# A change to a kernel

A Trainium2 kernel in raw Bass. Each change is traced through the code before it is run; then its result is given, and at the end why.

## The inputs

From the reference program:

~~~python
D_MODEL = 1024
BATCH = 1
SEQ = 256
DEPTH = 1
D_MIX = 2 * D_MODEL
EPS = 1e-6
NEG_INF = -1e30
ATT_WIDTH = D_MIX // 4
ATT_HEAD_DIM = 64
ATT_HEADS = ATT_WIDTH // ATT_HEAD_DIM
MOBA_BLOCK = 256
MOBA_TOPK = 3
MOBA_Q_CHUNK = 32
SSM_WIDTH = D_MIX // 2
SSM_HEAD_DIM = 64
SSM_HEADS = SSM_WIDTH // SSM_HEAD_DIM
SSM_GROUPS = 2
SSM_STATE = 128
SSM_CONV = 4
SSM_CHUNK = 128
SSM_CONV_DIM = SSM_WIDTH + 2 * SSM_GROUPS * SSM_STATE
MLSTM_WIDTH = D_MIX // 4
MLSTM_HEAD_DIM = 128
MLSTM_HEADS = MLSTM_WIDTH // MLSTM_HEAD_DIM
MLSTM_CONV = 4
MLSTM_CHUNK = 128
FFN_HIDDEN = 11 * D_MODEL // 4
FFN_CONV = 3
PROJ_SIZES = (ATT_WIDTH, ATT_WIDTH, ATT_WIDTH,
              SSM_WIDTH, SSM_CONV_DIM, SSM_HEADS,
              2 * MLSTM_WIDTH, MLSTM_WIDTH, MLSTM_WIDTH,
              MLSTM_HEADS, MLSTM_HEADS)
P_IN = sum(PROJ_SIZES)
kernel_name = "hybrid_moba_ssd_mlstm_convglu"
~~~

The reference program's inputs, by name, type and shape:

~~~text
x: float32 [1, 256, 1024]
norm1_w: float32 [1, 1024]
w_in: float32 [1, 1024, 6168]
q_norm_w: float32 [1, 64]
k_norm_w: float32 [1, 64]
ssm_conv_w: float32 [1, 4, 1536]
ssm_conv_b: float32 [1, 1536]
ssm_dt_bias: float32 [1, 16]
ssm_a_log: float32 [1, 16]
ssm_d: float32 [1, 16]
ssm_norm_w: float32 [1, 1024]
mlstm_conv_w: float32 [1, 4, 1024]
mlstm_conv_b: float32 [1, 1024]
mlstm_i_bias: float32 [1, 4]
mlstm_f_bias: float32 [1, 4]
mlstm_norm_w: float32 [1, 512]
w_out: float32 [1, 2048, 1024]
norm2_w: float32 [1, 1024]
ffn_w_up: float32 [1, 1024, 5632]
ffn_conv_w: float32 [1, 3, 2816]
ffn_conv_b: float32 [1, 2816]
ffn_w_down: float32 [1, 2816, 1024]
~~~

## The kernel

This version passes the check below. Parts that the changes do not touch are left out, as marked.

~~~python
from contextlib import ExitStack
import concourse.bass as bass
from concourse import mybir
F32 = mybir.dt.float32
F32R = mybir.dt.float32r
ACT = mybir.ActivationFunctionType
ALU = mybir.AluOpType
AX = mybir.AxisListType
P = 128
EPS = 1e-6
NEG = -1e30
def columns(D, SH):
    AW, SW = D // 2, D
    MW = D // 2
# ... lines 15 to 21 left out
    GC = 512
    groups = [o_xbc, o_xbc + GC, o_xbc + 2 * GC, o_mqk, o_mqk + GC, o_mv, 0, AW, o_mo, 2 * AW, o_z, o_z + GC]
    return groups, o_dt, o_if
OUT_PAIRS = [0, 12, 14, 2, 4, 6, 8, 10]
def build(nc, A, out):
    _, T, D = A["x"].shape
    NT = T // P
    KD = D // P
    AW, DH = D // 2, 64
    AH = AW // DH
    SW = D
    SH, NG = SW // 64, 2
    MW = D // 2
    MH = MW // P
# ... lines 36 to 38 left out
    GC = 512
    SCALE_A = DH ** -0.5
    SCALE_M = float(P) ** -0.5
    VA = 132
    assert (T, D, SH, AH, MH) == (256, 1024, 16, 8, 4) and FC % 2 == 0 and FJ % 2 == 1
# ... lines 44 to 52 left out
    with ExitStack() as ctx:
        def sb(name, shape, dt=F32):
            return ctx.enter_context(nc.sbuf_tensor(name, shape, dt))
        def sem(name):
            return ctx.enter_context(nc.semaphore(name))
        x_pad = sb("x_pad", [P, NT, D + 1])
        x_sb = x_pad[:, :, 0:D]
        w_b = sb("w_b", [P, KD + NR * 2048])
        wraw = w_b[:, KD:].rearrange("p (r n) -> p r n", r=NR)
        n1 = w_b[:, 0:KD]
        whi = sb("whi", [P, NR, 2048], F32R)
        wlo = sb("wlo", [P, NR, 2048], F32R)
        hT = sb("hT", [P, KD, 2, T], F32R)
        hT_hi, hT_lo = hT[:, :, 0, :], hT[:, :, 1, :]
        mixT_hi = sb("mixT_hi", [P, 8, T], F32R)
        mixT_lo = sb("mixT_lo", [P, 8, T], F32R)
        xn = sb("xn", [P, NT, D])
        yT = xn[:, :, :].rearrange("p a n -> p (a n)").rearrange("p (c t) -> p c t", c=KD)
        stat = sb("stat", [P, 40])
        par = sb("par", [P, P + 4 * FC + 2 + 4 + KD])
        ident = sb("ident", [P, P])
        cmask = sb("cmask", [P, 384])
        ones = sb("ones", [P, P])
        gr = sb("gr", [P, 2, T])
        rbc = sb("rbc", [P, T])
        rdiag = sb("rdiag", [P, NT, P])
        expa = sb("expa", [16, 1])
        ld = sb("ld", [16, T])
        mrow = sb("mrow", [4, T])
        mstart = sb("mstart", [4, 1])
        cols = sb("cols", [P, 6 * 16 + 5 * 4])
        sums = sb("sums", [P, AH, 8])
        sums2 = sb("sums2", [P, 2, NT * AH])
        vaug = sb("vaug", [P, NT, MH, VA])
        mqkT = sb("mqkT", [P, 8, T])
        acc = sb("acc", [P, 2, 2, T])
        junk = acc[:, :, :, :].rearrange("p a b t -> p (a b t)")
        xbcT = sb("xbcT", [P, 12, T])
        qkT = xbcT
        v_att = xbcT[:, 8:12, :].rearrange("p c t -> p (c t)").rearrange("p (c n) -> p c n", c=NT)
        so_b = sb("so_b", [P, 1024])
        so = so_b[:, :].rearrange("p (c n) -> p c n", c=NT)
        rows_low = so_b[:, 0:T]
        seg_b = sb("seg_b", [P, 2048])
        seg = seg_b[:, :].rearrange("p (a h c l) -> p a c h l", a=2, c=NT, h=4)
        w24 = seg_b[:, 2 * P:2 * P + KD * 64].rearrange("p (q n) -> p q n", n=32)
        xdt_b = sb("xdt_b", [P, 2048])
        xdt = xdt_b[:, :].rearrange("p (c n) -> p c n", c=NT)
        pT = xdt_b[:, 0:4 * 384].rearrange("p (a n) -> p a n", a=4)
        r_u, r_e, r_v, r_l = (xdt_b[0:16, i * 512:(i + 1) * 512].rearrange("r (a t) -> r a t", a=2) for i in range(4))
        turned_b = xdt_b[:, 0:384]
        sz_b = sb("sz_b", [P, 2048])
        szT = sz_b[:, :].rearrange("p (c t) -> p c t", c=KD)
        qk_rows = sz_b[:, :].rearrange("p (i n) -> p i n", i=2)
# ... lines 107 to 116 stand in the diff
        w24_both = w24_b.rearrange("p (k n) -> p k n", k=KD)
# ... lines 118 to 124 stand in the diff
        cb_b = sb("cb_b", [P, 512])
        cbT = cb_b[:, :].rearrange("p (g c l) -> p g c l", g=NG, c=NT)
# ... lines 127 to 133 stand in the diff
        mx = [ctx.enter_context(nc.psum_tensor(f"mx{i}", [P, 1024], F32)) for i in range(2)]
        bank = [mx[0][:, 0:512], mx[0][:, 512:1024], mx[1][:, 0:512], mx[1][:, 512:1024]]
        def turned_home(c):
            return bank[c][:, 0:T] if c < 4 else pj[1][:, (c - 4) * T:(c - 3) * T]
        four_low, four = (m[:, :].rearrange("p (b x) -> p b x", b=2)[:, :, 0:2 * VA]
                          .rearrange("p b (h e) -> p b h e", e=VA)[:, :, :, 0:P + 1] for m in mx)
        def home2(c):
            return bank[c % 4][:, c // 4 * T:(c // 4 + 1) * T]
        y_home = (bank[2], bank[1], bank[2], bank[3])
        def four_of(ap):
            return ap.rearrange("p (b h) e -> p b h e", b=2)[:, :, :, 0:P + 1]
        C_DT, C_LD, C_DTE = (0, 16), (32, 48), 80
        C_G, C_ENM, C_WI = (96, 100), (104, 108), 112
        _, p_n2, p_scw, p_scb, p_mcw, p_mcb, p_mn, p_sn = 0, 8, 16, 64, 76, 108, 116, 120
        p_fcw, p_fcb, p_qn = P, P + 3 * FC, P + 4 * FC
        p_b3 = p_qn + 2
        p_D = p_b3 + 4
        bias3 = par[:, p_b3:p_b3 + 4]
        names = """x_in0 x_in1 par_in w24_in consts wdma0 wdma1 wdma2 hi_done lo_done lo_pool unit_done
# ... lines 153 to 161 stand in the diff
            x2_ps x2_ready ssq2 ms2 rt2 r2_ready rdiag_ready rbc_ps rbc_ready h2_ps h2_hi h2_lo gscaled
            low_copied summed gbase gtap gconv gact gprod ghi glo tail_added last_ps res_ready out_done""".split()
        s = type("Signals", (), {name: sem(name) for name in names})
        wdma = [s.wdma0, s.wdma1, s.wdma2]
        w0_in = [s.w0_in0, s.w0_in1, s.w0_in2, s.w0_in2]
        ld_rows = nc.dram_tensor("ld_rows", [1, SH * T], F32)
        m_rows_d = nc.dram_tensor("m_rows_d", [1, MH * T], F32)
        block = ctx.enter_context(nc.Block())
        def in_unit(u):
            return A["w_in"][(u - 1) * P:u * P, :]
        def out_unit(i):
# ... lines 173 to 197 left out
        def conv_home(u):
            return {3: mx[1], 4: mx[0], 5: pj[0], 7: mx[1], 9: pj[0]}.get(u, pj[1])
# ... lines 200 to 206 left out
        def tail_home(k):
            t, at, n = TAIL[k]
            return mx[t][:, at:at + n] if k < 3 else pj[k - 3][:, 0:n]
# ... lines 210 to 229 left out
        def _(sp):
            def slot_free(u):
                if not isinstance(u, int) or u >= NR:
                    lo_ready(sp, u - NR)
            def keep_rows():
                sp.wait_ge(s.rows_mx, 1)
                sp.dma_start(ld_rows.ap().rearrange("o (r t) -> (o r) t", t=T), ld[:, :]).then_inc(s.rows_kept, 16)
                sp.dma_start(m_rows_d.ap().rearrange("o (r t) -> (o r) t", t=T), mrow[:, :]).then_inc(s.rows_kept, 16)
            def spread_m():
                sp.wait_ge(s.rows_kept, 32)
                sp.dma_start(Wm_b[:, 0:1024], m_rows_d.ap().to_broadcast([P, MH * T])).then_inc(s.mb_spread, 16)
            def spread_ld(j):
                if j >= 2:
                    sp.wait_ge(s.y_ps, j - 1)
# ... lines 244 to 250 stand in the diff
            rows_jobs = {8: [(keep_rows, ())], 9: [(spread_m, ())], 10: [(spread_ld, (0,)), (spread_ld, (1,))],
                         15: [(spread_el, ())], 18: [(spread_ld, (2,))], 20: [(spread_ld, (3,))]}
            sp.dma_start(x_sb[:, 0, :], A["x"][0, 0:P, :]).then_inc(s.x_in0, 16)
            sp.dma_start(x_sb[:, 1, :], A["x"][0, P:T, :]).then_inc(s.x_in1, 16)
            sp.dma_start(w_b[:, 0:KD + 512], A["w0a"][:, :]).then_inc(s.w0_in0, 16)
            sp.dma_start(w_b[:, KD + 512:KD + 1024], A["w0b"][:, :]).then_inc(s.w0_in1, 16)
            sp.dma_start(w_b[:, KD + 1024:KD + 2048], A["w0c"][:, :]).then_inc(s.w0_in2, 16)
            sp.dma_start(w24, A["w24"].rearrange("p (q n) -> p q n", n=32)).then_inc(s.w24_in, 16)
            for u in range(1, U_OUT):
                slot_free(u)
                sp.dma_start(wraw[:, u % NR, :], in_unit(u)).then_inc(wdma[u % NR], 16)
                if u == 1:
                    sp.dma_start(par[:, :], A["par"][:, :]).then_inc(s.par_in, 16)
                for job, args in rows_jobs.get(u, []):
                    job(*args)
            for i in range(len(OUT_PAIRS)):
                slot_free(U_OUT + i)
                sp.dma_start(wraw[:, (U_OUT + i) % NR, :], out_unit(i)).then_inc(wdma[(U_OUT + i) % NR], 16)
            def load_up(u, slot, j, half):
                slot_free(u)
                sp.dma_start(wraw[:, slot, :], up_unit(j, half)).then_inc(wdma[slot], 16)
            def load_down(u, slot, j):
                slot_free(u)
                sp.dma_start(wraw[:, slot, :], down_unit(j)).then_inc(wdma[slot], 16)
# ... lines 275 to 279 left out
            with sp.Fori(0, FJ - 2) as m:
# ... lines 281 to 284 left out
            sp.wait_ge(s.res_ready, 2)
            sp.dma_start(out[0, 0:P, :], x_sb[:, 0, :]).then_inc(s.out_done, 16)
            for k in (2, 3, 4):
                t, at, n = TAIL[k]
                sp.wait_ge(s.res_ready, k + 1)
                sp.dma_start(out[0, P:T, at:at + n], x_sb[:, t, at:at + n]).then_inc(s.out_done, 16)
            sp.wait_ge(s.out_done, 16 * 4)
        NCONST = 10
        @block.gpsimd
        def _(pool):
# ... lines 295 to 304 left out
            const(pool.memset(vaug[:, :, :, P:VA], 1.0))
# ... lines 306 to 329 left out
            pool.wait_ge(s.w_exp, MH * NT)
            wv = Wm_b[:, 0:1024].rearrange("p (a t) -> p a t", t=P)
            pool.affine_select(out=wv, in_=wv, compare_op=ALU.is_ge, fill=0.0, base=0,
                               pattern=[[0, MH * NT], [1, P]], channel_multiplier=-1).then_inc(s.w_sel, 1)
# ... lines 334 to 345 left out
        def _(act):
            def split(u, slot=None, count=None):
# ... lines 348 to 352 left out
                nc.scalar.copy(whi[:, slot, :], wraw[:, slot, :]).then_inc(s.hi_done, 1)
# ... lines 354 to 375 left out
            def conv_low(u):
                act.wait_ge(s.unit_done, u + 1)
                if u >= 4:
                    act.wait_ge(s.conv_sum, u - 3)
                nc.scalar.copy(conv_half(u), part_of(conv_home(u), 1)).then_inc(s.conv_low, 1)
            def conv_base(g, b):
                if g:
                    act.wait_ge(s.conv_sum, 2 * g + b - 1)
# ... lines 384 to 390 left out
            def conv_act(g, b):
                act.wait_ge(s.conv_done, 2 * g + b + 1)
                c = (g - 3 if g >= 3 else g) * 4 + 2 * b
                nc.scalar.activation((mqkT if g >= 3 else xbcT)[:, c:c + 2, :], acc[:, b, :, :], ACT.Silu).then_inc(s.conv_act, 1)
            def rows_copy():
                act.wait_ge(s.small_ps, 1)
                nc.scalar.copy(rows_low[0:16, :], bank[0][32:48, 0:T]).then_inc(s.rows_copied, 1)
                nc.scalar.copy(rows_low[64:80, :], bank[0][96:112, 0:T]).then_inc(s.rows_copied, 1)
# ... lines 399 to 405 left out
            def rows_softplus():
                act.wait_ge(s.par_in, 16)
                act.wait_ge(s.rows_abs, 1)
                nc.scalar.activation(r_e, r_e, ACT.Exp, scale=-1.0).then_inc(s.rows_e, 1)
                nc.scalar.activation(expa[:, :], bias3[0:16, 3:4], ACT.Exp).then_inc(s.expa_r, 1)
                act.wait_ge(s.rows_v, 1)
                nc.scalar.activation(r_l, r_v, ACT.Ln).then_inc(s.rows_l, 1)
            def rows_exps():
                act.wait_ge(s.rows_mx, 1)
                nc.scalar.activation(r_dec[:, 0:P], ld[:, 0:P], ACT.Exp, bias=ld[:, P - 1:P], scale=-1.0).then_inc(s.rows_ex, 1)
                for c, row in enumerate((32, 64)):
                    nc.scalar.activation(turned_b[row:row + 4, 2 * P:3 * P], r_enm[:, c * P:(c + 1) * P], ACT.Exp,
                                         scale=-1.0).then_inc(s.rows_ex, 1)
                nc.scalar.activation(turned_b[64:68, P:T], mrow[:, P:T], ACT.Exp, bias=mstart[:, 0:1], scale=-1.0).then_inc(s.rows_ex, 1)
                nc.scalar.copy(turned_b[32:48, 0:T], ld[:, :]).then_inc(s.rows_ex, 1)
                nc.scalar.copy(turned_b[96:100, 0:T], r_g).then_inc(s.rows_ex, 1)
            def w_exp():
                act.wait_ge(s.mb_spread, 16)
                act.wait_ge(s.cols_ready, 6)
                for h in range(MH):
                    for c in range(NT):
                        nc.scalar.activation(Wm[:, h, c, :], Wm[:, h, c, :], ACT.Exp, scale=-1.0,
                                             bias=cols[:, C_G[c] + h:C_G[c] + h + 1]).then_inc(s.w_exp, 1)
# ... lines 429 to 441 stand in the diff
                    for h in range(4):
                        nc.scalar.activation(seg[:, j % 2, c, h, :], seg[:, j % 2, c, h, :], ACT.Exp,
                                             bias=cols[:, C_LD[c] + 4 * j + h:C_LD[c] + 4 * j + h + 1]).then_inc(s.seg_exp, 1)
            def mv_copy():
# ... lines 446 to 454 stand in the diff
            def qk_square(g):
                group_computed(g)
                nc.scalar.activation(qk_rows[:, g - G_AQ, :], pj[g % 2][:, :], ACT.Square).then_inc(s.qk_sq, 1)
            def qk_root(i):
                act.wait_ge(s.qk_ms, i + 1)
                r = sums2[:, i, :]
                nc.scalar.activation(r, r, ACT.Sqrt).then_inc(s.qk_rt, 1)
            def qk_evac(i):
                act.wait_ge(s.qkT_ps, i + 1)
                nc.scalar.activation(qkT[:, 4 * i:4 * i + 4, :], mx[0][:, :].rearrange("p (c t) -> p c t", c=4), ACT.Copy,
                                     scale=par[:, p_qn + i:p_qn + i + 1]).then_inc(s.qk_normed, 1)
            def av_copy():
                group_computed(G_AV)
                nc.scalar.copy(v_att, pj[G_AV % 2][:, :].rearrange("p (c n) -> p c n", c=NT)).then_inc(s.av_ready, 1)
# ... lines 469 to 473 left out
            def exp_table():
                nc.scalar.preload_act_table(ACT.Exp)
            def z_low(i):
                act.wait_ge(s.unit_done, U_Z + i + 1)
                nc.scalar.copy(szT[:, 2 * i:2 * i + 2, :], high(i % 2, 1)).then_inc(s.z_low, 1)
# ... lines 479 to 481 left out
            def p_exp(h):
                act.wait_ge(s.p_masked, h + 1)
                for t, (a, b) in enumerate(((0, P), (P, 384))):
                    nc.scalar.activation(pr[h][:, a:b], pr[h][:, a:b], ACT.Exp, scale=SCALE_A,
                                         bias=sums[:, h, 2 + t:3 + t], accum_out=sums[:, h, 4 + t:5 + t]).then_inc(s.p_exp, 1)
            def pT_copy(h):
# ... lines 488 to 490 left out
                nc.scalar.copy(pT[:, h % 4, :], turned_p(h)).then_inc(s.pT_copied, 1)
            def att_hi(r):
                act.wait_ge(s.o_ps, 2 * r + 2)
                nc.scalar.copy(mixT_hi[:, r, :], out_home(r)).then_inc(s.att_hi, 1)
            def m_norm(c):
                act.wait_ge(s.h_ready, c + 1)
                nc.scalar.activation(junk[:, c * 512:(c + 1) * 512].rearrange("p (h d) -> p h d", h=MH),
                                     nu[:, c, :, 0:P], ACT.Square).then_inc(s.mnorm_sq, 1)
# ... lines 499 to 510 left out
            def at(slot, job, *args):
                jobs.setdefault(slot, []).append((job, args))
            def first_at(slot, job, *args):
                first_jobs.setdefault(slot, []).append((job, args))
# ... lines 515 to 520 left out
            first_at(3, conv_low, 2)
            at(3, rows_exps)
            at(3, silu_table)
            first_at(4, conv_low, 3)
# ... lines 525 to 528 left out
            first_at(5, conv_low, 4)
# ... lines 530 to 532 left out
            first_at(6, conv_low, 5)
            at(6, conv_base, 2, 1)
            at(6, conv_act, 2, 0)
            first_at(7, conv_low, 6)
            first_at(7, conv_act, 2, 1)
            first_at(7, conv_base, 3, 0)
            first_at(8, conv_low, 7)
            first_at(8, conv_base, 3, 1)
            at(8, conv_act, 3, 0)
            first_at(9, conv_low, 8)
            first_at(9, conv_base, 4, 0)
            at(9, conv_act, 3, 1)
            first_at(10, conv_low, 9)
            at(10, conv_base, 4, 1)
            at(10, conv_act, 4, 0)
# ... lines 548 to 557 stand in the diff
            for j in range(4):
                at((11, 12, 16, 17)[j], seg_exp, j)
            at(14, qk_square, G_AQ)
            at(15, qk_root, 0)
            at(16, qk_square, G_AK)
            at(18, qk_evac, 1)
            at(18, mo_evac)
            at(19, m_norm, 0)
            at(20, av_copy)
            for h in (0, 1):
                at(19, p_exp, h)
            for h in (2, 3):
                at(20, p_exp, h)
            first_at(21, pT_copy, 0)
            first_at(21, pT_copy, 1)
            at(21, z_low, 0)
            at(21, m_norm, 1)
            first_at(22, z_low, 1)
# ... lines 576 to 590 left out
            first_at(26, att_hi, 2)
            first_at(26, att_hi, 3)
            for h in range(4, AH):
                at(24, pT_copy, h)
            for g in range(NG):
# ... lines 596 to 598 left out
            def piece_hi(u, k):
# ... lines 600 to 603 left out
                cs = slice(k * 512, (k + 1) * 512)
                nc.scalar.copy(whi[:, u, cs], wraw[:, u, cs]).then_inc((s.w0_hi, s.w1_hi)[u], 1)
            def h_hi(c):
                act.wait_ge(s.hT_ps, c + 1 if c < 4 else KD)
# ... lines 608 to 632 left out
            nc.scalar.copy(w24hi, w24).then_inc(s.w24_hi, 1)
            for c in range(4, KD):
# ... lines 635 to 643 left out
            def x2_square(half, t):
                act.wait_ge(s.x2_ready, 2 * half + t + 1)
                cs = slice(half * 512, (half + 1) * 512)
                nc.scalar.activation(xn[:, t, cs], x_sb[:, t, cs], ACT.Square,
                                     accum_out=stat[:, 32 + 2 * half + t:33 + 2 * half + t]).then_inc(s.ssq2, 1)
            def x2_hi(half):
                for c in range(4 * half, 4 * half + 4):
                    act.wait_ge(s.h2_ps, c + 1)
                    if c == KD - 1:
# ... lines 653 to 663 left out
            def low_copy(i, h):
                act.wait_ge(s.unit_done, up_count(i, h))
                nc.scalar.copy(low[:, h, :, :], high(h, 1)).then_inc(s.low_copied, 1)
# ... lines 667 to 672 left out
            def last_gate(i, b):
                for k in range(2):
# ... lines 675 to 685 left out
                    nc.scalar.copy(gT_hi[:, b, k, :], glu[:, k, :]).then_inc(s.ghi, 1)
# ... lines 687 to 691 left out
            def gate_hi(i, b):
                act.wait_ge(s.gprod, i + 1)
                nc.scalar.copy(gT_hi[:, b, :, :], glu).then_inc(s.ghi, 1)
# ... lines 695 to 713 left out
        def _(dve):
# ... lines 715 to 769 left out
            def rows_scans():
                dve.wait_ge(s.expa_r, 1)
                link(nc.vector.tensor_scalar(r_dta, r_u[:, 0, :], expa[:, 0:1], -1.0, ALU.mult, ALU.mult))
                for c in range(NT):
                    q = slice(c * P, (c + 1) * P)
# ... lines 775 to 794 left out
            def conv_sum(u):
                dve.wait_ge(s.conv_low, u - 1)
                hi = part_of(conv_home(u), 0)
                nc.vector.tensor_tensor(hi, hi, conv_half(u), ALU.add).then_inc(s.conv_sum, 1)
# ... lines 799 to 813 left out
            def xs_evac(c, half):
                dve.wait_ge(s.cols_ready, 6)
                dve.wait_ge(s.xs_ps, 2 * c + half + 1)
                ps = bank[half].rearrange("p (h d) -> p h d", h=8)
                cs = slice(half * GC, (half + 1) * GC)
                def of(ap):
                    return ap.rearrange("p (h d) -> p h d", h=8)
                if c == 0:
                    nc.vector.tensor_tensor(of(xw_b[:, cs]), ps, heads(cols[:, C_DTE + 8 * half:C_DTE + 8 * half + 8], 64), ALU.mult)
                d = C_DT[c] + 8 * half
                nc.vector.tensor_tensor(of(xdt[:, c, cs]), ps, heads(cols[:, d:d + 8], 64), ALU.mult).then_inc(s.xs_done, 1)
            def skip(g):
                dve.wait_ge(s.conv_act, 2 * g + 2)
                for c in range(4 * g, 4 * g + 4):
                    mark(nc.vector.tensor_scalar(yT[:, c, :], xbcT[:, c, :], par[:, p_D + c:p_D + c + 1], None, ALU.mult))
            def inter_evac():
                dve.wait_ge(s.inter_ps, 1)
                dve.wait_ge(s.el_ready, 1)
                for g in range(NG):
                    el = EL[:, 4 * g:4 * g + 4, :]
                    nc.vector.tensor_tensor(el, bank[2 + g].rearrange("p (c l) -> p c l", c=4), el, ALU.mult).then_inc(s.inter_read, 1)
                dve.wait_ge(s.inter_read, NG)
                settled()
                nc.vector.tensor_tensor(yT[:, :, P:T], yT[:, :, P:T], EL, ALU.add).then_inc(s.inter_done, 1)
            def mt(j):
                dve.wait_ge(s.seg_masked, j + 1)
                dve.wait_ge(s.bc_copied, 2)
                for c in range(NT):
                    cb = cbT[:, j // 2, c, :].unsqueeze(1).to_broadcast([P, 4, P])
                    nc.vector.tensor_tensor(seg[:, j % 2, c, :, :], seg[:, j % 2, c, :, :], cb, ALU.mult).then_inc(s.mt_ready, 1)
            def y_add(j):
                dve.wait_ge(s.y_ps, j + 1)
                if j == 0:
# ... lines 847 to 867 stand in the diff
                nv = four_of(nu[:, 1, :, :])
                nc.vector.tensor_tensor(nv, nv, four, ALU.add).then_inc(s.nu_part, 1)
            def m_rows(c):
                dve.wait_ge(s.nu_part, c + 1)
                den = stat[:, 24 + 4 * c:28 + 4 * c]
                raw = nu[:, c, :, P:P + 1].rearrange("p h o -> p (h o)")
                link(nc.vector.scalar_tensor_tensor(out=den, in0=raw, scalar=-1.0, in1=raw, op0=ALU.mult, op1=ALU.max))
                link(nc.vector.tensor_tensor(den, den, cols[:, C_ENM[c]:C_ENM[c] + 4], ALU.max))
                link(nc.vector.reciprocal(den, den))
                nv = nu[:, c, :, 0:P]
                nc.vector.tensor_tensor(nv, nv, heads(den, P), ALU.mult).then_inc(s.h_ready, 1)
            def m_ssq(c):
                dve.wait_ge(s.mnorm_sq, c + 1)
                st = stat[:, 8 + 4 * c:12 + 4 * c]
                link(nc.vector.tensor_reduce(st, junk[:, c * 512:(c + 1) * 512].rearrange("p (h d) -> p h d", h=MH), AX.X, ALU.add))
                nc.vector.tensor_scalar(st, st, 1.0 / P, EPS, ALU.mult, ALU.add).then_inc(s.mnorm_ssq, 1)
            def m_gate(c):
# ... lines 885 to 888 left out
                nv = nu[:, c, :, 0:P]
                link(nc.vector.tensor_tensor(nv, nv, heads(st, P), ALU.mult))
                nc.vector.tensor_tensor(nv, nv, so[:, c, :].rearrange("p (h d) -> p h d", h=MH), ALU.mult).then_inc(s.ml_rows, 1)
# ... lines 892 to 943 left out
            def y_ms():
                dve.wait_ge(s.yg_ssq, 1)
                nc.vector.tensor_scalar(stat[:, 20:24], bank[0][:, 0:4], 1.0 / GC, EPS, ALU.mult, ALU.add).then_inc(s.yg_ms, 1)
# ... lines 947 to 953 left out
            def add_ssm():
                dve.wait_ge(s.unit_done, U_OUT + 6)
                dve.wait_ge(s.yg_r, 1)
                for t in range(NT):
                    dve.wait_ge(s.x2_att, t + 1)
                    nc.vector.scalar_tensor_tensor(out=x_sb[:, t, :], in0=mx[t][:, :], scalar=stat[:, 20 + 2 * t:21 + 2 * t],
                                                   in1=x_sb[:, t, :], op0=ALU.mult, op1=ALU.add).then_inc(s.x2_g0, 1)
            jobs, first_jobs = {}, {}
            def at(slot, job, *args):
                jobs.setdefault(slot, []).append((job, args))
            def first_at(slot, job, *args):
                first_jobs.setdefault(slot, []).append((job, args))
            at(0, rows_softplus)
            first_at(2, rows_scans)
            first_at(3, conv_sum, 2)
            at(3, conv_taps, 0, 0)
            at(3, conv_taps, 0, 1)
            first_at(4, conv_sum, 3)
            at(4, conv_taps, 1, 0)
            first_at(5, conv_sum, 4)
            at(5, conv_taps, 1, 1)
            at(5, conv_taps, 2, 0)
            first_at(6, conv_sum, 5)
            at(6, conv_taps, 2, 1)
            first_at(7, conv_sum, 6)
            at(7, cols_copy)
            at(7, conv_taps, 3, 0)
            first_at(8, conv_sum, 7)
            at(8, xs_evac, 0, 0)
            at(8, xs_evac, 0, 1)
            at(8, conv_taps, 3, 1)
            first_at(9, conv_sum, 8)
            first_at(9, xs_evac, 1, 0)
            first_at(9, xs_evac, 1, 1)
            first_at(9, conv_taps, 4, 0)
            first_at(10, conv_sum, 9)
            at(10, conv_taps, 4, 1)
            at(11, skip, 0)
            at(11, skip, 1)
            at(12, inter_evac)
# ... lines 994 to 999 stand in the diff
                    at((12, None, 16, 18)[j], mt, j)
                if j < 2:
# ... lines 1002 to 1008 stand in the diff
                at(15 + 2 * i, qk_scale, i)
# ... lines 1010 to 1016 stand in the diff
                    at(19 + r, job, 2 * r + 1)
            first_at(21, m_rows, 1)
            at(21, z_sum, 0)
            at(21, m_gate, 0)
            at(21, m_ssq, 1)
            first_at(22, p_mask, 4)
            first_at(22, p_mask, 5)
            first_at(22, z_sum, 1)
            at(22, m_gate, 1)
            at(22, z_sum, 2)
# ... lines 1027 to 1033 left out
            first_at(26, att_lo, 2)
            first_at(26, att_lo, 3)
# ... lines 1036 to 1038 left out
            for g in range(NG):
# ... lines 1040 to 1047 left out
            def piece_lo(u, k):
                cs = slice(k * 512, (k + 1) * 512)
# ... lines 1050 to 1059 left out
            right = slice(D // 2, D)
# ... lines 1061 to 1080 left out
            for c in range(4, KD):
# ... lines 1082 to 1091 left out
            def add_mix(half, t):
# ... lines 1093 to 1096 left out
                cs = slice(half * 512, (half + 1) * 512)
# ... lines 1098 to 1198 left out
            nc.vector.scalar_tensor_tensor(out=x_sb[:, 1, 512:1024], in0=mx[1][:, 512:1024], scalar=stat[:, 39:40], in1=x_sb[:, 1, 512:1024],
# ... lines 1200 to 1206 left out
        def _(pe):
# ... lines 1208 to 1212 left out
            def channels_first(ps, slot, half, turned=None, pieces=None, between=None):
                for k in range(4):
# ... lines 1215 to 1221 left out
                    for c in range(4):
                        w = slice(k * 512 + c * P, k * 512 + (c + 1) * P)
                        ins = products(ps[:, c * T:(c + 1) * T], whi[:, slot, w], wlo[:, slot, w], hT_hi[:, kk, :], hT_lo[:, kk, :],
                                       kk == 0 and c % 2 == 0, kk == KD - 1, shared=True)
                return ins
            def tokens_first(ps, slot, half):
                for k in range(4):
                    kk = half * 4 + k
                    w = slice(k * 512, (k + 1) * 512)
                    for t in range(NT):
                        q = slice(t * P, (t + 1) * P)
                        ins = products(ps[:, t * 512:(t + 1) * 512], hT_hi[:, kk, q], hT_lo[:, kk, q],
                                       whi[:, slot, w], wlo[:, slot, w], kk == 0, kk == KD - 1)
                return ins
            def pairs(home, slot, ks, turned=None, narrow_first=False):
                for k in ks:
                    if turned:
                        pe.wait_ge(turned, k + 1)
                    for j in range(2):
                        w = slice(k * 256 + j * P, k * 256 + (j + 1) * P)
# ... lines 1242 to 1245 left out
                        ins = nc.tensor.matmul(ps[:, 0:T], wlo[:, slot, w], hT[:, k, 0, :], start=early, stop=k == KD - 1, skip_group_check=True)
# ... lines 1247 to 1249 left out
            def rows_times_pair(dst, a_hi, a_lo, slot, first, last, ready=None, z_read=False, ffn=False):
                for k in range(2):
                    if ready:
                        ready(k)
                    for t in range(NT):
                        if z_read and k == 0:
                            pe.wait_ge(s.z_sum, NT + t + 1)
                        q = slice(t * P, (t + 1) * P)
                        for half in range(2):
                            w = slice(k * 1024 + half * 512, k * 1024 + (half + 1) * 512)
# ... lines 1260 to 1262 left out
            def transpose(dst, src, k=P):
                return nc.tensor.transpose(dst, src, ident[0:k, 0:k])
            def mm(dst, a, b, start=True, stop=True):
                return nc.tensor.matmul(dst, a, b, start=start, stop=stop)
            def turn_rows(rows_sem, ps_sem):
                for t in range(NT):
                    pe.wait_ge(rows_sem, t + 1)
                    for c in range(KD):
# ... lines 1271 to 1273 left out
            def turn_scaled(t, c):
                return mm(turned_home(c)[:, t * P:(t + 1) * P], x_sb[:, t, c * P:(c + 1) * P], rdiag[:, t, :])
# ... lines 1276 to 1282 left out
            def turn_right(t):
                for c in range(4, KD):
# ... lines 1285 to 1311 left out
            def small_proj():
                pe.wait_ge(s.w24_lo, 1)
                for k in range(KD):
                    pe.wait_ge(s.lo_T, k + 1)
                    mm(bank[0][:, 0:T], w24_both[:, k, :], hT_hi[:, k, :], k == 0, False)
                    ins = mm(bank[0][:, 0:T], w24_both[:, k, :], hT_lo[:, k, :], False, k == KD - 1)
# ... lines 1318 to 1325 left out
            def xs_turn(c):
# ... lines 1327 to 1329 left out
                else:
                    pe.wait_ge(s.xs_done, 2)
                for half in range(2):
                    for i in range(4):
                        ins = transpose(bank[half][:, i * P:(i + 1) * P], xbcT[:, 4 * half + i, c * P:(c + 1) * P])
                    ins.then_inc(s.xs_ps, 1)
            def bc():
                pe.wait_ge(s.conv_act, 6)
                pe.wait_ge(s.xs_done, 4)
                for g in range(NG):
                    for c in range(NT):
                        q = slice(c * P, (c + 1) * P)
                        k = 2 * g + c
# ... lines 1343 to 1361 stand in the diff
                if j == 0:
                    pe.wait_ge(s.inter_read, NG)
                elif j == 1:
                    pe.wait_ge(s.bc_copied, 2)
                else:
                    pe.wait_ge(s.nu_part, 2)
                for c in range(NT):
                    for h in range(4):
                        hh = 4 * j + h
                        rows = slice(64 * (h % 2), 64 * (h % 2) + 64)
# ... lines 1372 to 1383 stand in the diff
                    pe.wait_ge(s.conv_act, 10)
                else:
                    pe.wait_ge(s.sw_ready, 1)
                q = slice(c * P, (c + 1) * P)
                for h in range(MH):
                    ins = mm(bank[3][:, h * P:(h + 1) * P], mqkT[:, 4 + h, q], mqkT[:, h, q])
                ins.then_inc(s.sc_ps, 1)
            def four_mm(lhs, rhs, signal, home=1):
# ... lines 1392 to 1416 stand in the diff
                                        qk_rows[:, i, t * 512 + c * P:t * 512 + (c + 1) * P])
                ins.then_inc(s.qkT_ps, 1)
            def s_out(h):
                pe.wait_ge(s.qk_normed, 2)
                if h < 2:
                    pe.wait_ge(s.mo_ready, 1)
                elif h in (4, 5):
                    pe.wait_ge(s.p_masked, h - 1)
                elif h >= 6:
                    pe.wait_ge(s.pT_copied, h - 5)
                hp = slice(64 * (h % 2), 64 * (h % 2) + 64)
                q, k = qkT[hp, h // 2, :], qkT[hp, 4 + h // 2, :]
                mm(score_home(h)[:, 0:P], q[:, 0:P], k[:, 0:P])
                mm(score_home(h)[:, P:384], q[:, P:T], k).then_inc(s.s_ps, 1)
# ... lines 1431 to 1443 left out
            def o_out(h):
# ... lines 1445 to 1451 left out
                mm(o[:, 0:T], v_att[:, 0, 64 * h:64 * h + 64], pT[:, h % 4, 0:T], True, False)
                mm(o[:, P:T], v_att[:, 1, 64 * h:64 * h + 64], pT[:, h % 4, T:384], False, True).then_inc(s.o_ps, 1)
            def ml_turn():
                pe.wait_ge(s.ml_rows, NT)
                pe.wait_ge(s.pT_copied, 4)
                for b in range(2):
                    for i in range(2):
                        for c in range(NT):
                            ins = transpose(bank[b][:, i * T + c * P:i * T + (c + 1) * P], nu[:, c, 2 * b + i, 0:P])
                    ins.then_inc(s.mlT_ps, 1)
            def y_ssq():
                pe.wait_ge(s.yg_sum, NG)
                pe.wait_ge(s.mlT_lo, MH)
                for t in range(NT):
                    for g in range(NG):
                        ins = mm(bank[0][:, 2 * t + g:2 * t + g + 1], szT[:, 4 * g, t * P:(t + 1) * P], ones[:, 0:1])
                ins.then_inc(s.yg_ssq, 1)
            jobs = {}
            def at(slot, job, *args):
                jobs.setdefault(slot, []).append((job, args))
            at(0, small_proj)
            at(6, cols_turn)
# ... lines 1474 to 1492 stand in the diff
                at(18, s_out, h)
            for h in range(4):
                at(20 + h // 2 * 2, pT_out, h)
                at(21, s_out, h + 4)
                at(23, o_out, h)
                at(24, pT_out, h + 4)
            for h in range(4, AH):
                at(25, o_out, h)
            at(23, ml_turn)
            at(26, y_ssq)
            pe.wait_ge(s.consts, 1)
            for _ in range(12):
                mm(bank[3][:, 0:P], ones[:, :], ones[:, :])
# ... lines 1506 to 1510 left out
            for u in range(U_OUT):
# ... lines 1512 to 1527 left out
                elif u < 2 * NCONV:
                    pairs(conv_home(u), u % NR, range(KD), narrow_first=u == 2).then_inc(s.unit_done, 1)
                elif u >= U_Z:
                    pairs(pj[u % 2], u % NR, range(KD), narrow_first=u == U_Z + NT).then_inc(s.unit_done, 1)
# ... lines 1532 to 1547 left out
            for i, kc in enumerate(OUT_PAIRS[:-1]):
# ... lines 1549 to 1556 left out
                rows_times_pair(mx if 4 <= i < 6 else pj, [a for a, _ in parts], [b for _, b in parts], u % NR, i in (0, 4, 6), i in (3, 5),
# ... lines 1558 to 1560 left out
            def last_pair(half, t):
                kc, u = OUT_PAIRS[-1], U_FFN - 1
                for k in range(2):
                    a_hi, a_lo = mix(kc + k)
                    w = slice(k * 1024 + half * 512, k * 1024 + (half + 1) * 512)
# ... lines 1566 to 1575 left out
            def spread_r():
                pe.wait_ge(s.rdiag_ready, NT)
                for t in range(NT):
                    ins = mm(bank[3][:, t * P:(t + 1) * P], ones[:, :], rdiag[:, t, :])
# ... lines 1580 to 1587 left out
            def down(i, b, slot, unit, first=False, last=False):
# ... lines 1589 to 1592 left out
                rows_times_pair(mx, [gT_hi[:, b, k, :] for k in range(2)], [gT_lo[:, b, k, :] for k in range(2)],
# ... lines 1594 to 1596 left out
            first, rest = range(KD // 2), range(KD // 2, KD)
# ... lines 1598 to 1604 left out
            def step(i, b, first=False, last=False):
                for h in range(2):
                    pe.wait_ge(s.summed, i * 2 + (h + 1))
                    lo_ready(pe, step_unit(i, h))
                    pairs(pj[h], step_slot(h), range(KD), narrow_first=h == 0 and not first).then_inc(s.unit_done, 1)
# ... lines 1610 to 1613 left out
            def tail(k, c):
                t, at, n = TAIL[k]
                q, w = slice(t * P, (t + 1) * P), slice(c * 1024 + at, c * 1024 + at + n)
# ... lines 1617 to 1628 left out
def laid_out(inputs):
    import numpy as np
    x = np.ascontiguousarray(inputs["x"])
    D = x.shape[2]
    KD = D // P
    SH = inputs["ssm_d"].shape[1]
# ... lines 1635 to 1643 left out
    w24 = np.zeros((P, KD, 64), np.float32)
    for c, n, o in ((0, SH, o_dt), (32, 4, o_if + 4), (36, 4, o_if)):
        w24[:, :, c:c + n] = w_in[:, o:o + n].reshape(KD, P, n).transpose(1, 0, 2)
    par = np.zeros((P, P + 4 * FC + 2 + 4 + KD), np.float32)
# ... lines 1648 to 1661 left out
    par[:, col:col + KD] = np.repeat(np.asarray(inputs["ssm_d"])[0], D // SH).reshape(KD, P).transpose(1, 0)
    in_pairs = (1, 2, 3, 4, 10, 11)
    w_rows = np.concatenate([rows for g, o in enumerate(groups)
                             for rows in ([rows_to_lines(w_in[:, c:c + 256], KD) for c in (o, o + 256)] if g in in_pairs
                                          else [rows_to_lines(w_in[:, o:o + 512], 4)])])
    return {
        "x": x,
        "w0a": np.concatenate([np.asarray(inputs["norm1_w"]).reshape(KD, P).transpose(1, 0), w_rows[0:P, 0:512]], axis=1),
# ... lines 1670 to 1672 left out
        "w24": w24.reshape(P, KD * 64),
        "par": par,
        "w_out": np.concatenate([rows_to_lines(w_out[kc * P:(kc + 2) * P, :], 2) for kc in OUT_PAIRS]),
        "w_up": np.concatenate([rows_to_lines(w, KD) for w in up]),
        "w_down": rows_to_lines(w_down, 2),
    }
def kernel(**inputs):
# ... lines 1680 to 1685 left out
    for name, laid in laid_out(inputs).items():
        a = _np.ascontiguousarray(laid)
        arrays[f"in_{name}"] = a
        args[name] = nc.dram_tensor(f"in_{name}", a.shape, _mybir.dt.from_np(a.dtype), kind="ExternalInput").ap()
# ... lines 1690 to 1694 left out
~~~

## The check

Each version is built for the chip and then run in the instruction-level simulator with its race detector on. The run must end, and the outputs must be finite and agree with the reference within bounds. A version can fail by a data race, a semaphore race, a deadlock, NaN or inf, wrong values, a read of memory that it has not written, or a refusal by the build. The simulator fills memory that was never written with NaN and refuses most reads of bytes that still belong to an earlier tile.

## Change 1, to the kernel above

~~~diff
--- before.py
+++ after.py
@@ -107,10 +107,8 @@
         r_nli, r_cumf, r_g, r_enm = (sz_b[0:4, i * T:(i + 1) * T] for i in range(4))
         r_dec = sz_b[0:16, 5 * T:6 * T]
         r_dta = sz_b[0:16, 6 * T:7 * T]
-        xw_b = sb("xw_b", [P, 1056])
-        ktok = xw_b[:, 0:512].rearrange("p (h e) -> p h e", h=MH)
-        Cst = xw_b[:, 512:512 + MH * VA].rearrange("p (h e) -> p h e", h=MH)
-        EL = xw_b[:, 0:1024].rearrange("p (c l) -> p c l", c=KD)
+        xw_b = sb("xw_b", [P, 1024])
+        sx = xw_b[:, 0:512].rearrange("p (h t) -> p h t", h=MH)
         Wm_b = sb("Wm_b", [P, NT * MH * VA])
         Wm = Wm_b[:, 0:1024].rearrange("p (h c t) -> p h c t", h=MH, c=NT)
         w24_b = mixT_hi[:, :, :].rearrange("p c t -> p (c t)")[:, 0:KD * P]
@@ -118,7 +116,7 @@
         w24hi, w24lo = (w24_b.rearrange("p (q h n) -> p q h n", h=2, n=32)[:, :, h, :] for h in range(2))
         nu = Wm_b[:, :].rearrange("p (c h e) -> p c h e", c=NT, h=MH)
         st_b = sb("st_b", [P, 1024])
-        Sst = st_b[:, :].rearrange("p (g n) -> p g n", g=NG)
+        EL = st_b[:, :].rearrange("p (c l) -> p c l", c=KD)
         sw = st_b[:, :].rearrange("p (c h t) -> p c h t", c=NT, h=MH)
         low = st_b[:, :].rearrange("p (h j t) -> p h j t", h=2, j=2)
         gv = mqkT[:, 0:4, :].rearrange("p (h j) t -> p h j t", h=2)
@@ -127,7 +125,7 @@
         glu = cb_b[:, :].rearrange("p (i t) -> p i t", i=2)
         pr = [cb_b[:, 0:384], xw_b[:, 0:384], sz_b[:, 1024:1408], sz_b[:, 1536:1920], seg_b[:, 0:384],
               cb_b[:, 0:384], xw_b[:, 0:384], seg_b[:, 384:768]]
-        btok = sb("btok", [P, NG, P])
+        cb_past = sb("cb_past", [P, NG, P])
         gT_hi = mixT_hi[:, 0:4, :].rearrange("p (a i) t -> p a i t", a=2)
         gT_lo = mixT_lo[:, 0:4, :].rearrange("p (a i) t -> p a i t", a=2)
         pj = [ctx.enter_context(nc.psum_tensor(f"pj{i}", [P, 1024], F32)) for i in range(2)]
@@ -153,9 +151,9 @@
             w0_in0 w0_in1 w0_in2 w0_first w0_hi w0_lo w1_hi w1_lo ssq0_left ssq0_right ssq1_left ssq1_right root_inv diag0 diag1 rt1 xn_first xn_second hT_ps hi_T lo_T w24_hi w24_lo small_ps rows_copied rows_gates gates_in
             rows_abs rows_e rows_v rows_l expa_r rows_mx rows_kept mb_spread ldb_even ldb_odd rows_ex rows_sc cols_ps cols_ready
             w_exp w_sel vec conv_base conv_done conv_act mv_ready mo_ready av_ready z_low z_sum z_ready
-            conv_low conv_sum xs_ps xs_done bc_ps bc_copied st_ps st_copied el_spread el_ready inter_ps inter_read inter_done
+            conv_low conv_sum xs_ps xs_done bc_ps bc_copied el_spread el_ready inter_ps inter_read inter_done
             seg_exp seg_masked mt_ready y_ps y_added
-            kt_ps ktok_ready sc_ps sw_ready cst_ps cst_copied num0_ps nu_part int1_ps int1_done num1_ps
+            sx_ps sx_ready sc_ps sw_ready num0_ps nu_part int1_ps int1_done num1_ps
             h_ready mnorm_sq mnorm_ssq mnorm_rt ml_rows mlT_ps mlT_hi mlT_lo
             qk_sq qk_ms qk_rt qk_rows qkT_ps qk_normed s_ps p_masked p_exp p_scaled pT_ps pT_copied o_ps att_hi att_lo
             yg_ready yg_sq yg_sum yg_ssq yg_ms yg_rt yg_r ssmT_hi ssmT_lo x2_att x2_g0
@@ -244,7 +242,6 @@
                 sp.dma_start(seg_b[:, (j % 2) * 1024:(j % 2 + 1) * 1024],
                              ld_rows.ap()[:, j * 1024:(j + 1) * 1024].to_broadcast([P, 4 * T])).then_inc((s.ldb_even, s.ldb_odd)[j % 2], 16)
             def spread_el():
-                sp.wait_ge(s.st_ps, 1)
                 for a in range(2):
                     rows = ld_rows.ap().rearrange("o (c a t) -> o c a t", a=2, t=T)[:, :, a, P:T]
                     sp.dma_start(EL[64 * a:64 * a + 64, :, :], rows.to_broadcast([64, KD, P])).then_inc(s.el_spread, 16)
@@ -429,13 +426,10 @@
             def bc_copy():
                 act.wait_ge(s.bc_ps, 2)
                 nc.scalar.copy(cb_b[:, :], bank[0]).then_inc(s.bc_copied, 1)
-                nc.scalar.copy(btok[:, :, :].rearrange("p g n -> p (g n)"), bank[1][:, 0:NG * P]).then_inc(s.bc_copied, 1)
-            def st_copy():
-                act.wait_ge(s.st_ps, 1)
-                nc.scalar.copy(st_b[:, :], mx[1][:, :]).then_inc(s.st_copied, 1)
+                nc.scalar.copy(cb_past[:, :, :].rearrange("p g l -> p (g l)"), bank[1][:, 0:NG * P]).then_inc(s.bc_copied, 1)
             def el_exp():
                 act.wait_ge(s.el_spread, 32)
-                nc.scalar.activation(xw_b[:, 0:1024], xw_b[:, 0:1024], ACT.Exp).then_inc(s.el_ready, 1)
+                nc.scalar.activation(EL, EL, ACT.Exp).then_inc(s.el_ready, 1)
             def seg_exp(j):
                 act.wait_ge((s.ldb_even, s.ldb_odd)[j % 2], 16 * (j // 2 + 1))
                 for c in range(NT):
@@ -446,9 +440,6 @@
                 group_computed(G_MV)
                 nc.scalar.copy(vaug[:, :, :, 0:P],
                                pj[G_MV % 2][:, :].rearrange("p (c h d) -> p c h d", c=NT, h=MH)).then_inc(s.mv_ready, 1)
-            def cst_copy():
-                act.wait_ge(s.cst_ps, 1)
-                nc.scalar.copy(four_of(Cst), four_low).then_inc(s.cst_copied, 1)
             def nu0_copy():
                 act.wait_ge(s.num0_ps, 1)
                 nc.scalar.copy(four_of(nu[:, 0, :, :]), four).then_inc(s.nu_part, 1)
@@ -548,10 +539,8 @@
             at(11, conv_act, 4, 1)
             at(7, w_exp)
             at(10, bc_copy)
-            at(11, st_copy)
             at(12, el_exp)
             at(12, mv_copy)
-            at(16, cst_copy)
             at(17, qk_root, 1)
             at(17, nu0_copy)
             at(17, qk_evac, 0)
@@ -847,21 +836,22 @@
                     dve.wait_ge(s.inter_done, 1)
                 yv = yT[:, 2 * j:2 * j + 2, :]
                 nc.vector.tensor_tensor(yv, yv, y_home[j].rearrange("p (c t) -> p c t", c=2), ALU.add).then_inc(s.y_added, 1)
-            def ktok_evac():
-                dve.wait_ge(s.kt_ps, 1)
+            def sx_evac():
+                dve.wait_ge(s.sx_ps, 1)
                 dve.wait_ge(s.inter_done, 1)
                 dve.wait_ge(s.w_sel, 1)
                 w = Wm[:, :, 0, P - 1:P].to_broadcast([P, MH, P])
-                nc.vector.scalar_tensor_tensor(out=ktok, in0=bank[0].rearrange("p (h e) -> p h e", h=MH), scalar=SCALE_M,
-                                               in1=w, op0=ALU.mult, op1=ALU.mult).then_inc(s.ktok_ready, 1)
+                nc.vector.scalar_tensor_tensor(out=sx, in0=bank[0].rearrange("p (h t) -> p h t", h=MH), scalar=SCALE_M,
+                                               in1=w, op0=ALU.mult, op1=ALU.mult).then_inc(s.sx_ready, 1)
             def sw_evac(c):
                 dve.wait_ge(s.sc_ps, c + 1)
                 nc.vector.scalar_tensor_tensor(out=sw[:, c, :, :], in0=bank[3].rearrange("p (h t) -> p h t", h=MH),
                                                scalar=SCALE_M, in1=Wm[:, :, c, :], op0=ALU.mult, op1=ALU.mult).then_inc(s.sw_ready, 1)
             def int1_evac():
                 dve.wait_ge(s.int1_ps, 1)
+                dve.wait_ge(s.sw_ready, 2)
                 wi = cols[:, C_WI:C_WI + 4].rearrange("p (b h) -> p b h", b=2).unsqueeze(3).to_broadcast([P, 2, 2, P + 1])
-                nc.vector.tensor_tensor(four_of(nu[:, 1, :, :]), four, wi, ALU.mult).then_inc(s.int1_done, 1)
+                nc.vector.tensor_tensor(four_of(nu[:, 1, :, :]), four_low, wi, ALU.mult).then_inc(s.int1_done, 1)
             def nu1_evac():
                 dve.wait_ge(s.num1_ps, 1)
                 dve.wait_ge(s.int1_done, 1)
@@ -994,6 +984,7 @@
             for j in range(4):
                 if j == 2:
                     at(16, sw_evac, 1)
+                    at(16, int1_evac)
                 if j == 1:
                     first_at(13, mt, 1)
                 else:
@@ -1002,7 +993,7 @@
                     at(14, y_add, j)
                 else:
                     first_at(20, y_add, j)
-            at(14, ktok_evac)
+            at(14, sx_evac)
             at(14, sw_evac, 0)
             for i in range(2):
                 at(14 + 2 * i, qk_ssq, i)
@@ -1010,7 +1001,6 @@
             at(18, m_rows, 0)
             at(18, nu1_evac)
             at(19, m_ssq, 0)
-            first_at(18, int1_evac)
             for r in range(2):
                 for job in (p_mask, p_scale):
                     at(19 + r, job, 2 * r)
@@ -1343,19 +1333,15 @@
                         ins = mm(bank[0][:, k * P:(k + 1) * P], xbcT[:, 8 + g, q], xbcT[:, 10 + g, q])
                 ins.then_inc(s.bc_ps, 1)
                 for g in range(NG):
-                    ins = transpose(bank[1][:, g * P:(g + 1) * P], xbcT[:, 8 + g, 0:P])
+                    ins = mm(bank[1][:, g * P:(g + 1) * P], xbcT[:, 8 + g, 0:P], xbcT[:, 10 + g, P:T])
                 ins.then_inc(s.bc_ps, 1)
-            def state():
+            def inter():
                 pe.wait_ge(s.bc_copied, 2)
                 pe.wait_ge(s.conv_done, 8)
-                mm(bank[2], btok[:, 0, :], xw_b[:, 0:GC])
-                mm(bank[3][:, 0:3 * P], btok[:, 1, :], xw_b[:, GC:GC + 3 * P])
-                mm(bank[3][:, 3 * P:GC], btok[:, 1, :], xw_b[:, GC + 3 * P:2 * GC]).then_inc(s.st_ps, 1)
-            def inter():
-                pe.wait_ge(s.st_copied, 1)
                 for g in range(NG):
                     for i in range(4):
-                        ins = mm(bank[2 + g][:, i * P:(i + 1) * P], Sst[:, g, i * P:(i + 1) * P], xbcT[:, 10 + g, P:T])
+                        q = slice(g * GC + i * P, g * GC + (i + 1) * P)
+                        ins = mm(bank[2 + g][:, i * P:(i + 1) * P], xw_b[:, q], cb_past[:, g, :])
                 ins.then_inc(s.inter_ps, 1)
             def y_out(j):
                 pe.wait_ge(s.mt_ready, NT * (j + 1))
@@ -1372,12 +1358,12 @@
                         ins = mm(y_home[j][rows, h // 2 * T + c * P:h // 2 * T + (c + 1) * P], xdt[:, c, hh * 64:(hh + 1) * 64],
                                  seg[:, j % 2, c, h, :])
                 ins.then_inc(s.y_ps, 1)
-            def kt():
+            def scores_past():
                 pe.wait_ge(s.conv_act, 10)
                 pe.wait_ge(s.bc_copied, 2)
                 for h in range(MH):
-                    ins = transpose(bank[0][:, h * P:(h + 1) * P], mqkT[:, 4 + h, 0:P])
-                ins.then_inc(s.kt_ps, 1)
+                    ins = mm(bank[0][:, h * P:(h + 1) * P], mqkT[:, 4 + h, 0:P], mqkT[:, h, P:T])
+                ins.then_inc(s.sx_ps, 1)
             def scores(c):
                 if c == 0:
                     pe.wait_ge(s.inter_read, NG)
@@ -1392,25 +1378,21 @@
                 for h in range(MH):
                     ins = mm(mx[home][:, (h // 2) * 512 + (h % 2) * VA:(h // 2) * 512 + (h % 2) * VA + P + 1], lhs(h), rhs(h))
                 ins.then_inc(signal, 1)
-            def cst():
+            def int1():
                 pe.wait_ge(s.mv_ready, 1)
-                pe.wait_ge(s.ktok_ready, 1)
+                pe.wait_ge(s.sx_ready, 1)
                 pe.wait_ge(s.y_added, 2)
-                four_mm(lambda h: ktok[:, h, :], lambda h: vaug[:, 0, h, 0:P + 1], s.cst_ps, 0)
+                four_mm(lambda h: sx[:, h, :], lambda h: vaug[:, 0, h, 0:P + 1], s.int1_ps, 0)
             def num0():
                 pe.wait_ge(s.sw_ready, 2)
                 pe.wait_ge(s.y_added, 2)
                 four_mm(lambda h: sw[:, 0, h, :], lambda h: vaug[:, 0, h, 0:P + 1], s.num0_ps)
-            def int1():
+            def num1():
                 pe.wait_ge(s.nu_part, 1)
-                pe.wait_ge(s.cst_copied, 1)
-                four_mm(lambda h: mqkT[:, h, P:T], lambda h: Cst[:, h, 0:P + 1], s.int1_ps)
-            def num1():
-                pe.wait_ge(s.int1_done, 1)
                 four_mm(lambda h: sw[:, 1, h, :], lambda h: vaug[:, 1, h, 0:P + 1], s.num1_ps)
             def qk_turn(i):
                 pe.wait_ge(s.qk_rows, i + 1)
-                pe.wait_ge(*((s.cst_copied, 1), (s.qk_normed, 1))[i])
+                pe.wait_ge(*((s.int1_done, 1), (s.qk_normed, 1))[i])
                 for c in range(4):
                     for t in range(NT):
                         ins = transpose(mx[0][:, c * T + t * P:c * T + (t + 1) * P],
@@ -1474,19 +1456,17 @@
             at(7, xs_turn, 0)
             at(8, xs_turn, 1)
             at(9, bc)
-            at(10, state)
-            at(11, inter)
+            at(10, inter)
             at(13, y_out, 0)
             at(13, y_out, 1)
-            at(13, kt)
+            at(13, scores_past)
             at(13, scores, 0)
-            at(15, cst)
+            at(15, int1)
             at(15, scores, 1)
             at(16, num0)
             at(16, qk_turn, 0)
             at(17, qk_turn, 1)
-            at(17, int1)
-            at(18, num1)
+            at(17, num1)
             at(19, y_out, 2)
             at(19, y_out, 3)
             for h in range(4):
~~~

### Trace

1. Hunks in order.
- `xw_b` shrinks from 1056 to 1024 columns. `ktok`, `Cst` and the `xw_b` form of `EL` go, and `sx = xw_b[:, 0:512]` appears.
- `EL` becomes a view of `st_b`, and `Sst` goes.
- `btok` becomes `cb_past`, same shape.
- Signals `st_ps st_copied cst_ps cst_copied` go; `kt_ps ktok_ready` become `sx_ps sx_ready`.
- `spread_el` loses `wait_ge(s.st_ps, 1)`.
- ACT: `bc_copy` fills `cb_past`; `st_copy` and `cst_copy` go; `el_exp` works on `EL`.
- DVE: `ktok_evac` becomes `sx_evac`; `int1_evac` reads `four_low`, gains `wait_ge(s.sw_ready, 2)`, and moves from first slot 18 to 16.
- PE: `bc` makes past products in `bank[1]`; `state` goes; `inter` reads `xw_b` and `cb_past` at slot 10; `kt` becomes `scores_past`; `cst` and the old `int1` become a new `int1` at 15 into `mx[0]`; `num1` moves to 17 and waits `nu_part` 1; `qk_turn(0)` waits `int1_done`.

2. SSM algebra. `mm(bank[1][...], xbcT[:, 8+g, 0:P], xbcT[:, 10+g, P:T])` contracts the state dimension n and gives [s, l], s in the first chunk and l in the second. `inter` uses `xw_b[:, q]` as [s, channel] and `cb_past[:, g, :]` as [s, l], giving [channel, l]. The old path formed B times xw as [n, channel], then contracted with C over n, which is the same product reassociated. Indices: g=0,i=0 takes columns 0:128 to bank 2; g=0,i=3 takes 384:512; g=1,i=3 takes 896:1024 to bank 3 columns 384:512. `inter_evac` reads `bank[2+g]` with channel chunks 4g to 4g+3. They match.

3. Are the `inter` operands ready, and its banks free? `cb_past` is the second `bc_copied` increment and `inter` waits for 2. `xw_b` is written by `xs_evac(0, half)`, each write ahead of the `xdt` write that raises `xs_done`; `bc` waits `xs_done` 4 on the same PE queue, and `conv_done` 8 follows later on DVE. Banks 2 and 3 last held unit 7 (`conv_home` gives `mx[1]`), group 3 b=1, covered by `conv_done` 8. `bc` writes `bank[1]` after `xs_done` 4, so its old tenant has been read; its B and C chunks 8 to 11 are behind `conv_act` 6. All closed by kept waits.

4. Does moving `inter` to slot 10 block? It waits what `state` waited at slot 10: `bc_copied` from ACT slot 10 and `conv_done` 8 from DVE slot 8. No new edge to later work.

5. `EL` in `st_b`. The DMA writes 64 partitions by 8 by 128 twice, and `el_exp` waits `el_spread` 32. `ld_rows` is complete, since `spread_m` at job 9 waits `rows_kept` 32 on SP before job 15. `st_ps` protected `xw_b` against the matmuls of `state`; that buffer is no longer the target. What else holds `st_b` before this DMA? The printed views are `sw`, first written by DVE at slot 14, and `low`, in the FFN. The placement of `conv_half` is in left-out lines, so an earlier user cannot be excluded from the page. The SP load of unit 15 does pass `slot_free(15)`, hence the low part of unit 12, before `spread_el`; the body of `lo_ready` is also unseen. No printed line shows a conflict.

6. `sw_evac(0)` overwrites columns 0:512 of `st_b`. Are reads of `EL` finished? Slot 14 is filled with `sx_evac` before `sw_evac(0)`, and `sx_evac` waits `inter_done` 1, raised by the `yT` add that reads `EL`. That wait closes the overlap. The in-place multiply is separated from the add by `wait_ge(s.inter_read, NG)`.

7. `sx` in `xw_b`. PE reads of `xw_b` end with `inter_ps`, which precedes `inter_done`, which `sx_evac` waits for. The later tenant `pr[1]` is written by `p_mask` at slot 20; DVE has by then waited `int1_ps`, after which PE no longer reads `sx`.

8. mLSTM algebra. `scores_past` takes K [d, s] and Q [d, t] and yields [s, t] in `bank[0]` columns h*128. `sx_evac` multiplies by SCALE_M and by `Wm[:, :, 0, P-1:P]`, a value per partition s and head. `int1` takes `sx[:, h, :]` [s, t] and `vaug[:, 0, h, 0:129]` [s, e], giving [t, e]. The old form scaled K by the same weight, built [d, e], then applied Q: equal. The `wi` factor of shape [P,2,2,129] matches `four_low`. One PSUM input per DVE instruction, so it is legal.

9. PSUM tenants around `int1`. `bank[0]`: `bc` output was copied (`bc_copied` 2) before `scores_past`; `scores_past` output was read by `sx_evac` (`sx_ready` 1) before `int1`. `bank[1]`: `y_home[1]`, covered by `y_added` 2. `int1` writes offsets 0, 132, 512, 644, each 129 wide, so no bank is crossed. Then `qk_turn(0)` overwrites `mx[0]` after `int1_done` 1, whose instruction reads both banks. `scores(1)` is in bank 3 and does not meet that read.

10. Does `int1_evac` damage `Wm`? `nu[:, 1]` starts at column 528 and ends at 1056; `Wm` has heads 2 and 3 at 512:1024, both chunks. Readers are `sx_evac`, `sw_evac(0)` and `sw_evac(1)`. The added `wait_ge(s.sw_ready, 2)` covers the latter two, and `sx_evac` completed before `sx_ready`, hence before `int1_ps`. `nu0_copy` writes 0 to 525 and waits `num0_ps`, itself after `sw_ready` 2. The two writers are disjoint.

11. `num1` into `mx[1]`: `num0` output there is read by `nu0_copy`, which raises `nu_part` to 1. `sw_ready` 2 and `mv_ready` were awaited earlier on PE. Can `nu_part` 1 come from another source? `nu1_evac` raises it only after `num1_ps`, which needs `nu_part` 1, so the order is fixed. `nu1_evac` also waits `int1_done` 1 before reading `nu[:, 1]`. `y_out(2)` waits `nu_part` 2, protecting banks 2 and 3.

12. Deadlock walk. DVE 14: `y_add` 0 and 1, `sx_evac`, `sw_evac(0)` need PE 13. PE 15: `int1` needs those and `mv_ready` (ACT 12); `scores(1)` needs `sw_ready` 1. DVE 16: `sw_evac(1)`, then `int1_evac`, need PE 15 only. PE 16: `num0` needs `sw_ready` 2; `qk_turn(0)` needs `int1_done`, directly after. ACT 17: `nu0_copy`, then `qk_evac(0)`; PE 17: `qk_turn(1)`, `num1`. DVE 18: `nu1_evac`. No edge runs backward. ACT 16 loses `cst_copy`, whose signal has no waiter left, and no removed name survives in the printed code.

13. Weighing. Algebra, bank reuse and alias lifetimes all hold on printed lines, and SBUF shrinks. The riskiest new access is `int1_evac` writing `nu[:, 1]` over `Wm`, closed by `wait_ge(s.sw_ready, 2)`. The residue is an unseen earlier tenant of `st_b` against the now earlier `spread_el`, which would be a race. The forecast is a pass.

Verdict before the run: it passes the check (chance of passing: 80 in 100).

### Result

The version passed the check. It also gave the right result on a Trainium2 chip.

## Why change 1 passed

A near version failed with a data race:

~~~text
RaceCondition: Single-core race (core 0)
READ(Wm_b) without proper synchronization with prior op WRITE(Wm_b) which is DVE instruction #153, but this READ is only synchronized with DVE instructions through #151.
Prior Instruction I-1168 : DVE TensorTensor wait:S[int1_ps]>=1 out=[dt.float32@Wm_b_set+528:[[1056, 128], [132, 4], [1, 129]]] in=[dt.float32@mx0_set:[[1024, 128], [512, 2], [132, 2], [1, 129]], dt.float32@cols_set+112:[[116, 128], [1, 4], [0, 129]]] op=AluOpType.mult  update:S[int1_done]++1
[cut]
~~~

From that version to this one:

~~~diff
--- before.py
+++ after.py
@@ -850,4 +850,5 @@
             def int1_evac():
                 dve.wait_ge(s.int1_ps, 1)
+                dve.wait_ge(s.sw_ready, 2)
                 wi = cols[:, C_WI:C_WI + 4].rearrange("p (b h) -> p b h", b=2).unsqueeze(3).to_broadcast([P, 2, 2, P + 1])
                 nc.vector.tensor_tensor(four_of(nu[:, 1, :, :]), four_low, wi, ALU.mult).then_inc(s.int1_done, 1)
@@ -984,4 +985,5 @@
                 if j == 2:
                     at(16, sw_evac, 1)
+                    at(16, int1_evac)
                 if j == 1:
                     first_at(13, mt, 1)
@@ -1000,5 +1002,4 @@
             at(18, nu1_evac)
             at(19, m_ssq, 0)
-            first_at(16, int1_evac)
             for r in range(2):
                 for job in (p_mask, p_scale):
~~~

The easiest place to break is `int1_evac`. `nu[:, 1]` begins at column 4 × 132 = 528 of `Wm_b`, and its four runs of 129 end at 1053. `Wm` heads 2 and 3 occupy 512:1024, and `sw_evac(1)` still reads their chunk 1.

The near version queued `first_at(16, int1_evac)`, ahead of `at(16, sw_evac, 1)`. Its message names the write, DVE #153, at `Wm_b_set+528` with `update:S[int1_done]++1`, and a later READ synchronized only through #151. The reader is not named; it is likely `sw_evac(1)`. Ordering that read after the write would not have helped: it would then take the results of `int1_evac` where weights belong (not run).

Here `at(16, int1_evac)` follows `at(16, sw_evac, 1)`, and `dve.wait_ge(s.sw_ready, 2)` holds the write until both `sw_evac` calls have completed. `sx_evac` is covered through `sx_ready`, which `int1` awaits before raising `int1_ps`.

The deciding rule has two parts. The overlap comes from the code. That queue order alone does not make a Vector read after a Vector write safe comes from the Trainium skill's VectorE page and agrees with the message. The wait without the move would sit before the `sw_evac(1)` that must raise `sw_ready` to 2, so it would hang (not run).

The trace in hindsight. The forecast was right. Step 10 decided it: it found the 528 overlap and closed it with `sw_ready` 2; step 12 confirmed that `sw_evac(1)` precedes the wait on DVE. Step 7 is false in one number: "`pr[1]` is written by `p_mask` at slot 20". `at(19 + r, job, 2 * r + 1)` with r = 0 puts `p_mask(1)` in slot 19. Its conclusion stands, since DVE waits for `int1_ps` in slot 16. Step 5 rested on left-out lines for `conv_half` and `lo_ready`; the clean run settles its doubt about an earlier tenant of `st_b` for the checker.

To carry over. When an evacuation moves earlier and its output aliases an operand buffer, list every remaining reader of the overlapping columns, and check that each is issued before the write and that a completion semaphore covers it.
